# A change to a kernel

A Trainium2 kernel in raw Bass. Each change is traced through the code before it is run; then its result is given, and at the end why.

## The inputs

From the reference program:

~~~python
D_MODEL = 1024
BATCH = 1
SEQ = 512
DEPTH = 2
PLE_DIM = 256
HEAD_DIM = 64
SB_WIDTH = D_MODEL // 4
SB_HEADS = SB_WIDTH // HEAD_DIM
MLA_WIDTH = D_MODEL // 2
MLA_HEADS = MLA_WIDTH // HEAD_DIM
MLA_NOPE_DIM = 64
MLA_ROPE_DIM = 32
MLA_V_DIM = HEAD_DIM
MLA_Q_RANK = 384
MLA_KV_RANK = 256
CONV_WIDTH = D_MODEL // 4
CONV_K = 3
MIX_WIDTH = SB_WIDTH + MLA_WIDTH + CONV_WIDTH
IN_SIZES = (SB_WIDTH, SB_WIDTH, SB_WIDTH,
            MLA_Q_RANK, MLA_KV_RANK, MLA_ROPE_DIM,
            CONV_WIDTH, CONV_WIDTH, CONV_WIDTH)
IN_WIDTH = sum(IN_SIZES)
D_FF = 2816
Q_BLOCK = 128
ROPE_BASE = 10000.0
EPS = 1e-6
NEG_INF = -1e30
N_HEADS_A = 12
N_KV_A = 4
IDX_HEADS = 8
IDX_DIM = 64
IDX_ROPE_DIM = 32
TOPK_MAX = 256
DIL_PATTERNS = ((128, 1), (512, 4), (2048, 16))
HEADS_PER_DIL = 4
N_MEM_HEADS = 4
MEM_TOKENS = 256
D_FF_2 = ((8 * D_MODEL // 3 + 255) // 256) * 256
BLK = 128
ROPE_THETA = 10000.0
NEG = -1e30
A_IN = sum(A_SIZES)
B_IN = sum(B_SIZES)
def setup_inputs(seed=0):
    out = dict(first_inputs(seed))
    for name, value in second_inputs(seed + 1).items():
        if name != "x":
            out[name + "_2"] = value
    return out
def setup_inputs(seed=0):
    import zlib
    import numpy as np
    out = dict(_drawn_inputs(seed))
    spreads = {}
    factors = {'g_mla_q': 6.565,
     'g_mla_kv': 4.512,
     'g_ple_pre': 3.488,
     'l0_norm_mix_2': 7.922,
     'l0_norm_mem_2': 8.0,
     'l0_norm_ffn_2': 7.766,
     'l1_norm_mix_2': 8.0,
     'l1_norm_mem_2': 22.373,
     'l1_norm_ffn_2': 21.551}
    for name, (base, spread) in spreads.items():
        noise = np.random.default_rng([zlib.crc32(name.encode()), seed]).standard_normal(out[name].shape)
        drawn = base * np.exp(spread * noise) if base else spread * noise
        out[name] = __import__('jax').numpy.asarray(drawn.astype(out[name].dtype))
    for name, factor in factors.items():
        out[name] = (out[name] * factor).astype(out[name].dtype)
    return out
~~~

## The kernel

This version passes the check below. Parts that the changes do not touch are left out, as marked.

~~~python
from contextlib import ExitStack, contextmanager
import numpy as np
import concourse.bass as bass
from concourse import mybir
P = 128
D, S, DEPTH = 1024, 512, 2
KD = D // P
QB = S // P
PLE = 256
HD = 64
FF = 2816
KF = FF // P
QR, KVR = 384, 256
KQ, KKV = QR // P, KVR // P
MH, NOPE, ROPE = 8, 64, 32
MQ = NOPE + ROPE
SBH = 4
# ... lines 18 to 21 left out
EPS = 1e-6
# ... lines 23 to 29 left out
IN_A, IN_DSA, IN_DIL = 18, 18, 20
# ... lines 31 to 33 left out
V_MQ, V_MKV, V_CONV = 64, 67, 69
NV = V_CONV + 6
W_FFN0, W_MIX1, W_FFN1, W_FINAL, W_MEM0, W_MEM1, W_FIRST = range(0, 56, 8)
W_INV = 56
NW = W_INV + 3
C_ID, C_TRI, C_ONEN, C_PMLA, C_PFULL, C_PIDX = range(0, 6 * P, P)
# ... lines 40 to 45 stand in the diff
TWO_PI = 2.0 * np.pi
PI_A = float(np.float32(6.28125))
PI_B = float(int((TWO_PI - PI_A) * 2 ** 20) / 2 ** 20)
PI_C = float(TWO_PI - PI_A - PI_B)
ROUND = 12582912.0
class Counts:
# ... lines 52 to 60 left out
    def full(self, s, k=1):
        self.items[s.name] = self.items.get(s.name, 0) + k
        return self._value(s) + self.credit.get(s.name, 0)
    def room(self, s, k=1):
        self.items[s.name] = self.items.get(s.name, 0) + k
        return self._value(s)
    def now(self, s):
        return self._value(s) + self.credit.get(s.name, 0)
    @contextmanager
    def loop(self, n):
        self.calls += 1
        key = (str(self.e.engine), self.calls)
        self.e.nop(nofuse=True)
        with self.e.Fori(0, n) as i:
            before = dict(self.items)
            self.loops.append((i, self.trips.get(key, {})))
            yield i
            self.loops.pop()
        per = {s: v - before.get(s, 0) for s, v in self.items.items()}
        self.trips[key] = per
        for s, v in per.items():
            self.items[s] = before.get(s, 0) + n * v
def program(nc, A, trips):
# ... lines 84 to 90 left out
    def sb(name, shape, dt=F32, offset=None):
        n = int(np.prod(shape[1:])) * (2 if dt == BF16 else 4)
        o = region(-(-n // 32) * 32) if offset is None else offset
        return nc.alloc_sbuf_tensor_at(name, list(shape), dt, offset=o)
    KB = 1024
    X = sb("X", [P, KD, S])
    HH = sb("HH", [P, KD, S], F32R)
    HL = sb("HL", [P, KD, S], F32R)
    raw = sb("raw", [P, 2, TILES * P])
    WH = sb("WH", [P, 2, TILES * P], F32R)
    WL = sb("WL", [P, 2, TILES * P], F32R)
    RS = sb("RS", [P, S])
    RY = sb("RY", [P, S])
    YSS = sb("YSS", [P, S])
    XSS = YSS
    SQ = sb("SQ", [P, 2, S])
    T = sb("T", [P, 2, S])
    TLo = region(2 * KB)
    TL = sb("TL", [P, S], offset=TLo)
    Yo = region(16 * KB)
    Y = sb("Y", [P, KD, S], offset=Yo)
    GS, US = Y[:, 0:2], Y[:, 2:4]
    cf = sb("cf", [P, NC_F])
    mb = sb("mb", [P, NM], BF16)
    identb = sb("identb", [P, P], BF16)
    VALL = sb("VALL", [P, DEPTH * NV + NW])
    VL = sb("VL", [P, NV])
    tabM = sb("tabM", [P, 2, S])
    POS2 = sb("POS2", [P, S])
    zero = sb("zero", [P, 1])
    epsc, lnsc = sb("epsc", [P, 1]), sb("lnsc", [P, 1])
    stat = sb("stat", [P, 4, 4])
    top8 = sb("top8", [P, QB, 8])
    WIT = sb("WIT", [P, QB, IDXH])
# ... lines 125 to 127 left out
    PROJ = sb("PROJ", [P, 20, S], offset=ar)
    QM = sb("QM", [P, MH, S], offset=ar + 40 * KB)
    tabF = sb("tabF", [P, 2, S], offset=ar + 40 * KB)
    tabI = sb("tabI", [P, 2, S], offset=ar + 44 * KB)
    score = [sb(f"score{b}", [P, (b + 1) * P], offset=ar + 48 * KB + b * (b + 1) * 256) for b in range(QB)]
    SEL = [sb(f"SEL{b}", [P, (b + 1) * P], BF16, offset=ar + 53 * KB + b * (b + 1) * 128) for b in range(QB)]
    CH = sb("CH", [P, KQ + KKV, S], F32R, offset=ar + 56 * KB)
    CL = sb("CL", [P, KQ + KKV, S], F32R, offset=ar + 66 * KB)
    NH = sb("NH", [P, KD, MEM], F32R, offset=ar + 56 * KB)
# ... lines 137 to 143 stand in the diff
    PRAW = sb("PRAW", [P, 2, S], offset=ar + 48 * KB)
# ... lines 145 to 153 stand in the diff
    MS_Y, MS_X = PD[:, 0], PD[:, 1]
    credit = {}
    def sem(name, start=0):
        credit[name] = start
        return ctx.enter_context(nc.semaphore(name))
    landed = [sem("w_landed0"), sem("w_landed1")]
# ... lines 160 to 166 stand in the diff
    act_step = sem("act_step")
    x_ready = sem("x_ready")
    hh_ready, hl_ready = sem("hh_ready"), sem("hl_ready")
# ... lines 170 to 178 left out
    pj_done = sem("pj_done", 2)
    vt_ready, vt_done = sem("vt_ready"), sem("vt_done", 2)
    z_ready, zl_ready, zsp_ready, e_ready, w_ready = map(sem, ("z_ready", "zl_ready", "zsp_ready", "e_ready", "w_ready"))
    sbo_ready = sem("sbo_ready")
    cv_ready = sem("cv_ready")
# ... lines 184 to 190 stand in the diff
    key_shared = sem("key_shared")
    part_done = sem("part_done")
    lg_ready, lr_ready, lr_used = sem("lg_ready"), sem("lr_ready"), sem("lr_used", 2)
# ... lines 194 to 196 left out
    tab_arg, tab_ok = sem("tab_arg"), sem("tab_ok")
    out_done = sem("out_done")
    ident, tri, onen = cf[:, C_ID:C_ID + P], cf[:, C_TRI:C_TRI + P], cf[:, C_ONEN:C_ONEN + P]
# ... lines 200 to 205 stand in the diff
                n = (b + 1) * P
                q = QM[0:MQ, h, b * P:(b + 1) * P]
                yield h, q, [(PROJ[0:MQ, h, 0:n], mb[:, M_CAUSAL:M_CAUSAL + P], b * P, 0, n)], \
                    [VTM[:, j, h * HD:(h + 1) * HD] for j in range(b + 1)], slice(b * P, (b + 1) * P)
# ... lines 210 to 251 left out
    def row_width(row):
        return max(seg[-2] + seg[-1] for seg in row[2])
    def groups(values):
# ... lines 255 to 270 stand in the diff
            return [([KVM[:, 2 + c, b * P:(b + 1) * P] for b in range(MB)], VMEM[:, :, c * P:(c + 1) * P]) for c in range(2)]
        out = [([PROJ[:, 4 + c, b * P:(b + 1) * P] for b in range(QB)], VT[:, 0, :, c * P:(c + 1) * P]) for c in range(2)]
# ... lines 273 to 278 stand in the diff
    sb_bank = lambda b: (PA, PA, PB, PB)[b][:, b % 2, 0:S - b * P]
    block = ctx.enter_context(nc.Block())
    @block.sync
    def _(sp):
        n = Counts(sp, credit, trips)
        with n.loop(PIECES // 2) as i:
            for j in range(2):
                sp.wait_ge(w_split, n.room(w_split))
                sp.dma_start(raw[:, j], A["w"][bass.ds(2 * i + j, 1)].rearrange("a p n -> p (a n)")).then_inc(landed[j], 16)
        for k in range(KD):
            sp.wait_ge(yb_ready, DEPTH * KD + k + 1)
            sp.dma_start(A["out"][k], Y[:, k]).then_inc(out_done, 16)
        sp.wait_ge(out_done, 16 * KD)
    @block.gpsimd
    def _(pool):
        n = Counts(pool, credit, trips)
        pool.sem_inc(w_split, 2)
        pool.memset(zero[:], 0.0).then_inc(w_hi, 1)
        pool.wait_ge(w_hi, n.full(w_hi))
        pool.sem_inc(xs_used, 2)
# ... lines 299 to 305 left out
        def split_all(pieces, tiles=TILES):
# ... lines 307 to 309 left out
        def first_two_and_squares(tiles=TILES):
# ... lines 311 to 313 left out
        def sum_squares():
            for k in range(KD):
                pool.wait_ge(xs_ready, n.full(xs_ready))
                if k == 0:
                    ins = pool.tensor_tensor(XSS[:], SQ[:, 0], zero[:, 0:1].broadcast_to([P, S]), ALU.subtract)
                else:
                    ins = pool.tensor_tensor(XSS[:], XSS[:], SQ[:, k % 2], ALU.add)
# ... lines 321 to 350 left out
    def _(pe):
        n = Counts(pe, credit, trips)
        pe.sem_inc(piece_used, 2)
        def piece(slot, out, hi, lo, tiles, start=True, stop=True, cols=(0, P), first_tile=0, done=piece_used):
            for t in range(tiles):
                w = slice((first_tile + t) * P + cols[0], (first_tile + t) * P + cols[1])
                pe.matmul(out, WH[:, slot, w], hi[:, t], start=start and t == 0, stop=False)
                pe.matmul(out, WL[:, slot, w], hi[:, t], start=False, stop=False)
                mm = pe.matmul(out, WH[:, slot, w], lo[:, t], start=False, stop=stop and t == tiles - 1)
            if done is not None:
                mm.then_inc(done, 1)
        def first_pair(out0, out1):
            pe.wait_ge(w_split, n.full(w_split, 2))
            for k in range(KD):
# ... lines 365 to 367 left out
                for slot, out in enumerate((out0, out1)):
                    pe.matmul(out, WH[:, slot, w], HH[:, k], start=a, stop=False)
                    pe.matmul(out, WL[:, slot, w], HH[:, k], start=False, stop=False)
                    mm = pe.matmul(out, WH[:, slot, w], HL[:, k], start=False, stop=z)
# ... lines 372 to 407 left out
        def squares(k, width=S, out=MS_X):
            for i in range(k):
                pe.wait_ge(sq_ready, n.full(sq_ready))
                pe.matmul(out[:, 0:width], onen, SQ[:, i % 2, 0:width],
                          start=i == 0, stop=i == k - 1).then_inc(sq_used, 1)
        def project(pieces, rest=0):
            def pair(reused):
                for j in range(2):
                    if reused:
                        pe.wait_ge(pj_done, n.room(pj_done))
                    pe.wait_ge(w_split, n.full(w_split))
# ... lines 419 to 425 left out
        def to_tokens(which):
            pe.wait_ge(pj_done, n.now(pj_done))
            pe.wait_ge(rot_done, n.now(rot_done))
            pe.wait_ge(pt_done, n.now(pt_done))
            for v, (src, dst) in enumerate(v_list(which)):
                pe.wait_ge(vt_done, n.room(vt_done))
                bank = PC[:, v % 2]
# ... lines 433 to 445 stand in the diff
                pe.wait_ge(zsp_ready, n.full(zsp_ready))
                for k in range(b, QB):
                    o = sb_bank(b)[:, (k - b) * P:]
                    mm = pe.matmul(o, tri if k == b else onen, SBL[:, sb_at(k):sb_at(k) + sb_w(k)], start=False,
                                   stop=k == QB - 1, skip_group_check=True)
                mm.then_inc(e_ready, 1)
            def pv(h):
                pe.wait_ge(w_ready, w_base + QB * (h + 1))
                for b in range(QB):
                    o = PD[64 * (h % 2):64 * (h % 2) + 64, h // 2, b * P:S]
# ... lines 456 to 482 stand in the diff
            for v, (src, rows, tab, perm) in enumerate(rope_list(which)):
                pe.wait_ge(rot_done, n.room(rot_done))
                j = v % 2
                pe.matmul(PC[0:rows, j], cf[0:rows, perm:perm + rows], src[0:rows], start=True, stop=True).then_inc(rot_ready, 1)
        def attend(which):
            rows = RAN[which]()
            pe.wait_ge(rot_done, n.now(rot_done))
            pe.wait_ge(vt_done, n.now(vt_done))
            pe.wait_ge(ol_ready, n.now(ol_ready))
            exp_base, out_base = n.now(p_exp), n.now(ol_ready)
            turned = 0
            def scores(i):
                h, q, segs, values, cols = rows[i]
# ... lines 496 to 498 left out
                for seg in segs:
                    qa, key, mask, at_mask, at_key, w = (q, *seg) if q is not None else seg
                    mm = pe.matmul(bank[:, at_key:at_key + w], qa, key, start=at_key % S == 0, stop=mask is None, skip_group_check=True)
                    if mask is not None:
                        mm = pe.matmul(bank[:, at_mask:at_mask + mask.shape[-1]], identb[:], mask, start=False, stop=True,
# ... lines 504 to 514 left out
            def weigh(i):
                nonlocal weighed
                h, q, segs, values, cols = rows[i]
# ... lines 518 to 522 left out
                for b, v in enumerate(values):
                    mm = pe.matmul(o, v, slot(PRT, i, deep)[:, b * P:(b + 1) * P], start=b == 0, stop=b == len(values) - 1,
# ... lines 525 to 537 left out
        def out_projection(normed=True):
            pe.wait_ge(ol_ready, n.now(ol_ready))
            pe.wait_ge(pt_done, n.now(pt_done))
            with n.loop(KD // 2):
                for j in range(2):
                    output_room(normed)
                    pe.wait_ge(w_split, n.full(w_split))
# ... lines 545 to 547 left out
        def memory_heads():
            squares(KD, MEM, out=PB[:, 0])
            pe.wait_ge(ch_ready, n.full(ch_ready, KD))
            pe.wait_ge(cl_ready, n.full(cl_ready, KD))
            for c in range(4):
                pe.wait_ge(pj_done, n.room(pj_done))
# ... lines 554 to 568 stand in the diff
            pe.wait_ge(key_shared, n.full(key_shared))
            attend("mla")
            out_projection()
            ffn()
            n.full(x_ready, 2 * KD)
            pe.wait_ge(p_ready, n.full(p_ready, 2))
            pe.wait_ge(pj_done, n.now(pj_done))
            for m in range(KD):
                pe.wait_ge(pj_done, n.room(pj_done))
                if m % 4 == 0:
                    pe.wait_ge(w_split, n.full(w_split))
                piece(m // 4, PA[:, m % 2], PH, PL, 2, first_tile=2 * (m % 4), done=piece_used if m % 4 == 3 else part_done)
            pe.wait_ge(pj_done, n.now(pj_done))
# ... lines 582 to 585 left out
        for kind in ("dsa", "dil"):
# ... lines 587 to 609 left out
            else:
                pe.wait_ge(ol_ready, n.now(ol_ready))
                pe.wait_ge(pt_done, n.now(pt_done))
                with n.loop(KD // 4):
                    for j in range(4):
                        output_room(False)
                        if j % 2 == 0:
                            pe.wait_ge(w_split, n.full(w_split))
# ... lines 618 to 621 left out
    def _(act):
        n = Counts(act, credit, trips)
        def load(dst, src, s):
# ... lines 625 to 633 stand in the diff
        def tables_for(what):
            act.nop(nofuse=True)
            if what == LOG_EXP:
                act.preload_act_table_set(what)
            else:
                act.preload_act_table(what)
        def rstd(src, out, size, ready, extra=0.0, w=S):
            act.activation(TL[:, 0:w], src[:, 0:w], ACT.Ln, scale=-1.0 / size, bias=epsc[:, 0:1]).then_inc(act_step, 1)
            act.wait_ge(act_step, n.full(act_step))
            act.activation(out[:, 0:w], TL[:, 0:w], ACT.Exp, scale=-0.5, bias=0.0 if not extra else lnsc[:, 0:1]).then_inc(ready, 1)
        def pre_norm(gain, first=False, embedding=False):
            for k in range(KD):
                if not first:
                    act.wait_ge(x_ready, n.full(x_ready))
                if gain is not None:
                    act.activation(HH[:, k], X[:, k], ACT.Copy, scale=gain(k)).then_inc(hh_ready, 1)
                act.wait_ge(xs_used, n.room(xs_used))
                act.activation(SQ[:, k % 2], X[:, k], ACT.Square).then_inc(xs_ready, 1)
            if embedding:
                act.wait_ge(p_in, n.full(p_in, 16))
                act.activation(PH[:], PRAW[:], ACT.Copy).then_inc(p_ready, 1)
            act.wait_ge(xms_ready, n.full(xms_ready))
            rstd(MS_X, RS, D, rs_ready)
        def residual(gain, layer=None):
# ... lines 658 to 663 left out
        def squares(chunks, bank, size, out, extra=0.0, w=S):
            for k, c in enumerate(chunks):
                act.wait_ge(sq_used, n.room(sq_used))
                act.activation(SQ[:, k % 2, 0:w], c, ACT.Square).then_inc(sq_ready, 1)
            act.wait_ge(sq_used, n.now(sq_used))
            rstd(bank, out, size, rc_ready, extra, w)
        def ffn(normed=True):
            tables_for(ACT.Silu)
            with n.loop(KF // 2) as i:
                for j in range(2):
# ... lines 674 to 677 left out
                    act.activation(HIDH[:, bass.ds(2 * i + j, 1)].rearrange("p a n -> p (a n)"), US[:, j], ACT.Copy).then_inc(hidh_ready, 1)
# ... lines 679 to 686 left out
        def output(i, j, src, pieces):
            act.wait_ge(piece_used, n.full(piece_used, pieces))
            act.nop(nofuse=True)
            act.activation(Y[:, bass.ds(2 * i + j, 1)].rearrange("p a n -> p (a n)"), src, ACT.Copy)
            act.wait_ge(yss_step, n.room(yss_step))
            act.activation(SQ[:, j], src, ACT.Square).then_inc(ysq_ready, 1)
        def to_tokens(which):
            for v, (src, dst) in enumerate(v_list(which)):
                act.wait_ge(vt_ready, n.full(vt_ready))
                bank = PC[:, v % 2, 0:len(src) * P].rearrange("p (b c) -> p b c", c=P)
                act.activation(dst, bank, ACT.Copy).then_inc(vt_done, 1)
# ... lines 698 to 705 stand in the diff
                act.wait_ge(act_step, n.full(act_step))
                act.activation(e, e, ACT.Ln, bias=1.0).then_inc(zl_ready, 1)
            def weight(u):
                h, b = SB_UNITS[u]
                act.wait_ge(e_ready, n.full(e_ready))
# ... lines 711 to 721 stand in the diff
        def attend(which):
            rows = RAN[which]()
            used_base, turned = n.now(pv_done), 0
            deep, late = ring(which)
            for i in range(len(rows) + late + 1):
# ... lines 727 to 732 left out
                if 0 <= k < len(rows):
                    if k >= deep:
                        act.wait_ge(pv_done, used_base + k - deep + 1)
                    for g, m in groups(rows[k][3]):
                        act.wait_ge(pt_ready, n.full(pt_ready))
                        act.activation(slot(PRT, k, deep)[:, g * P:(g + m) * P], PC[:, turned % 2, 0:m * P], ACT.Copy).then_inc(pt_done, 1)
                        turned += 1
                if k > 0 and k % 8 == 0:
                    h = rows[k - 1][0]
                    act.wait_ge(pv_done, used_base + k)
                    act.activation(HH[:, O_AT[which] + h // 2], PD[:, (h // 2) % 2], ACT.Copy).then_inc(oh_ready, 1)
            n.full(pv_done, len(rows))
        def table(tab):
# ... lines 746 to 755 stand in the diff
            residual(lambda k: v_col(V_PRE_MIX + k))
# ... lines 757 to 770 stand in the diff
            with n.loop(KD // 2) as i:
                for j in range(2):
                    output(i, j, PC[:, j], 1)
            residual(lambda k: v_col(V_PRE2 + k))
# ... lines 775 to 779 left out
            with n.loop(KD // 2) as i:
                for j in range(2):
                    act.wait_ge(pj_done, n.full(pj_done))
                    act.activation(T[:, j], T[:, j], ACT.Sigmoid).then_inc(sg_ready, 1)
                    act.wait_ge(yb_ready, n.full(yb_ready))
                    act.wait_ge(yss_step, n.room(yss_step))
                    act.nop(nofuse=True)
                    act.activation(SQ[:, j], Y[:, bass.ds(2 * i + j, 1)].rearrange("p a n -> p (a n)"), ACT.Square).then_inc(ysq_ready, 1)
            tables_for(LOG_EXP)
            residual(lambda k: v_col(V_NEXT + k))
        for kind in ("dsa", "dil"):
# ... lines 791 to 816 left out
            act.wait_ge(piece_used, n.full(piece_used, KD if kind == "dsa" else KD // 2))
# ... lines 818 to 821 left out
    def _(dve):
        n = Counts(dve, credit, trips)
        for s in (yss_step, gu_free, pj_done, mla_done, rot_done, lr_used):
            dve.sem_inc(s, credit[s.name])
        dve.sem_inc(sq_used, 2)
        dve.sem_inc(pt_done, 2)
        def step(ins):
            ins.then_inc(dve_step, 1)
            dve.wait_ge(dve_step, n.full(dve_step))
        def low_part(k, gain):
            dve.wait_ge(hh_ready, n.full(hh_ready))
            dve.scalar_tensor_tensor(out=HL[:, k], in0=X[:, k], scalar=gain(k), in1=HH[:, k],
                                     op0=ALU.mult, op1=ALU.subtract).then_inc(hl_ready, 1)
# ... lines 835 to 853 stand in the diff
                    if per[j]:
                        dve.wait_ge(piece_used, n.full(piece_used, per[j]))
                    else:
                        dve.wait_ge(part_done, n.full(part_done))
                    x = X[:, bass.ds(2 * i + j, 1)].rearrange("p a n -> p (a n)")
                    dve.tensor_tensor(x, x, PC[:, j], ALU.add).then_inc(x_ready, 1)
# ... lines 860 to 865 left out
        def add_squares(j):
            dve.wait_ge(ysq_ready, n.full(ysq_ready))
            dve.tensor_tensor(YSS[:], YSS[:], SQ[:, j], ALU.add).then_inc(yss_step, 1)
            dve.wait_ge(yss_step, n.full(yss_step))
        def ffn(normed=True):
            dve.wait_ge(rs_ready, n.full(rs_ready))
            with n.loop(KF // 2) as i:
                for j in range(2):
                    dve.wait_ge(piece_used, n.full(piece_used))
                    dve.tensor_tensor(GS[:, j], PA[:, j], RS[:], ALU.mult).then_inc(gs_ready, 1)
                    dve.wait_ge(piece_used, n.full(piece_used))
                    dve.tensor_tensor(US[:, j], PB[:, j], RS[:], ALU.mult).then_inc(gu_free, 1)
                    dve.wait_ge(gu_free, n.full(gu_free))
                    dve.wait_ge(sg_ready, n.full(sg_ready))
                    dve.tensor_tensor(US[:, j], US[:, j], GS[:, j], ALU.mult).then_inc(hf_ready, 1)
# ... lines 881 to 887 left out
        def outputs():
            clear_sum()
            with n.loop(KD // 2):
                for j in range(2):
                    add_squares(j)
        def evacuate(first, count, scale=1.0):
# ... lines 894 to 899 stand in the diff
                first, count = 2, count - 2
            if count:
# ... lines 902 to 918 stand in the diff
        def low_of(src, c):
            dve.wait_ge(oh_ready, n.full(oh_ready))
# ... lines 921 to 927 stand in the diff
                step(dve.tensor_scalar(y, g, tap(2), None, ALU.mult))
# ... lines 929 to 936 stand in the diff
                j = v % 2
                dve.tensor_tensor(T[0:rows, j], PC[0:rows, j], tab[0:rows, 1], ALU.mult).then_inc(dve_step, 1)
                n.full(dve_step)
# ... lines 940 to 965 stand in the diff
            deep, late = ring(which)
            for i in range(len(rows) + late + 1):
                if i < len(rows):
                    dve.wait_ge(s_ready, n.full(s_ready))
                    dve.tensor_reduce(stat[:, i % deep, 0:1], score_bank(i, deep)[:, 0:row_width(rows[i])], AX.X, ALU.max,
                                      negate=True).then_inc(nm_ready, 1)
                if 1 <= i <= len(rows):
# ... lines 973 to 975 left out
                    dve.tensor_scalar(p, p, st[:, 2:3], None, ALU.mult).then_inc(p_norm, 1)
# ... lines 977 to 979 left out
        def select():
            for i in range((QB - 1) * IDXH):
# ... lines 982 to 984 left out
                if h == 0:
                    ins = dve.tensor_scalar(score[b][:], T[:, i % 2, 0:w], WIT[:, b, h:h + 1], None, ALU.mult)
                else:
                    ins = dve.scalar_tensor_tensor(out=score[b][:], in0=T[:, i % 2, 0:w], scalar=WIT[:, b, h:h + 1],
# ... lines 989 to 995 left out
            for turn_ in range(TOPK // 8):
                for b in range(1, QB):
                    dve.max(top8[:, b], score[b][:]).then_inc(dve_step, 1)
                dve.wait_ge(dve_step, n.full(dve_step, QB - 1))
                for b in range(1, QB):
                    dve.match_replace(score[b][:], top8[:, b], score[b][:], TAKEN).then_inc(dve_step, 1)
                dve.wait_ge(dve_step, n.full(dve_step, QB - 1))
            for b in range(1, QB):
                dve.tensor_scalar(SEL[b][:], score[b][:], TAKEN / 2, NEG, ALU.is_gt, ALU.mult).then_inc(sel_ready, 1)
        def table(pos, inv, tab):
            x, y = T[:, 0], T[:, 1]
            for t, (quarter, shift) in enumerate(((0.25, np.pi / 2), (0.0, 0.0))):
                step(dve.tensor_scalar(x, pos[:], w_col(W_INV + inv), None, ALU.mult))
                step(dve.tensor_scalar(y, x, 1.0 / TWO_PI, quarter, ALU.mult, ALU.add))
                step(dve.tensor_scalar(y, y, ROUND, None, ALU.add))
                step(dve.tensor_scalar(y, y, ROUND, None, ALU.subtract))
                for part in (PI_A, PI_B, PI_C):
                    step(dve.scalar_tensor_tensor(out=x, in0=y, scalar=-part, in1=x, op0=ALU.mult, op1=ALU.add))
# ... lines 1014 to 1031 stand in the diff
            dve.tensor_scalar(VL[:, 0:16], VALL[:, bass.ds(layer * NV, 16)], 0.5, None, ALU.mult)
            dve.tensor_scalar(VL[:, 16:], VALL[:, bass.ds(layer * NV + 16, NV - 16)], 1.0, None, ALU.mult).then_inc(vec_ok, 1)
            dve.wait_ge(vec_ok, n.full(vec_ok))
# ... lines 1035 to 1045 stand in the diff
            n.full(piece_used, KD)
            outputs()
            residual(V_POST_MIX, lambda k: v_col(V_PRE2 + k))
            ffn()
            residual(V_POST2, lambda k: v_col(V_PRE_PLE + k))
# ... lines 1051 to 1053 left out
            for m in range(KD):
                done = piece_used if m % 4 == 3 else part_done
                dve.wait_ge(done, n.full(done))
                dve.tensor_copy(PROJ[:, m], PA[:, m % 2]).then_inc(pj_done, 1)
            dve.wait_ge(rs_ready, n.full(rs_ready))
            clear_sum()
            n.full(pj_done, KD)
# ... lines 1061 to 1066 stand in the diff
            for j in range(2):
                gated(j, PB[:, j], Y[:, j], PROJ[:, j])
            with n.loop(KD // 2 - 1) as i:
                for j in range(2):
                    m = bass.ds(2 * i + (2 + j), 1)
                    gated(j, PA[:, j], Y[:, m].rearrange("p a n -> p (a n)"), PROJ[:, m].rearrange("p a n -> p (a n)"))
            residual(V_POST_PLE, lambda k: v_col(V_NEXT + k))
        for kind in ("dsa", "dil"):
# ... lines 1075 to 1082 left out
            for k in range(KD):
                dve.wait_ge(ch_ready, n.full(ch_ready))
# ... lines 1085 to 1103 left out
def constants():
    cf = np.zeros((P, NC_F), np.float32)
# ... lines 1106 to 1126 left out
def tiles(w, m, width=P):
    return w[:, m * P:m * P + width].reshape(-1, P, width).transpose(1, 0, 2)
def weight_stream(a):
    out = np.zeros((PIECES, P, TILES, P), np.float32)
    at = 0
    def put(*parts):
        nonlocal at
        t = 0
        for w in parts:
            out[at, :, t:t + w.shape[1], :w.shape[2]] = w
            t += w.shape[1]
        at += 1
    def ffn(gate, up, down):
        for m in range(KF):
            put(tiles(gate, m))
            put(tiles(up, m))
        for m in range(KD):
            t = tiles(down, m)
            for q in range(3):
                put(t[:, 8 * q:8 * q + DOWN[q]])
# ... lines 1147 to 1158 stand in the diff
        t[:, :, NOPE:MQ] = tiles(w[:, kv:], 0, ROPE)
        put(t)
        uq, ukv = a["w_mla_uq"][l], a["w_mla_ukv"][l]
        for h in range(MH):
# ... lines 1163 to 1173 left out
    cols = np.concatenate([np.arange(h * HD, (h + 1) * HD) for h in order])
# ... lines 1175 to 1202 left out
def vectors(a, inv):
    cols = lambda g: np.asarray(g).reshape(-1, P).T
# ... lines 1205 to 1213 left out
def lay_out(a):
    chunks = lambda x: np.ascontiguousarray(x.T.reshape(-1, P, x.shape[0]).transpose(1, 0, 2))
    cf, inv, masks = constants()
# ... lines 1217 to 1221 left out
def build(nc, arrays, trips):
    A = {k: nc.dram_tensor(f"in_{k}", v.shape, mybir.dt.from_np(v.dtype), kind="ExternalInput").ap() for k, v in arrays.items()}
    A["out"] = nc.dram_tensor("out_0", (KD, P, S), F32, kind="ExternalOutput").ap()
# ... lines 1225 to 1236 left out
~~~

## The check

Each version is built for the chip and then run in the instruction-level simulator with its race detector on. The run must end, and the outputs must be finite and agree with the reference within bounds. A version can fail by a data race, a semaphore race, a deadlock, NaN or inf, wrong values, a read of memory that it has not written, or a refusal by the build. The simulator fills memory that was never written with NaN and refuses most reads of bytes that still belong to an earlier tile.

## Change 1, to the kernel above

~~~diff
--- before.py
+++ after.py
@@ -40,6 +40,7 @@
 NC_F = 6 * P
 M_CAUSAL, M_STRICT, M_DIL16, M_BAND = 0, P, 2 * P, 3 * P
 NM = 3 * P + QB * S
+X_LOADS = KD + 2
 F32, F32R, BF16, I32 = mybir.dt.float32, mybir.dt.float32r, mybir.dt.bfloat16, mybir.dt.int32
 ALU, ACT, AX = mybir.AluOpType, mybir.ActivationFunctionType, mybir.AxisListType
 LOG_EXP = "natural_log_exp_and_others"
@@ -137,7 +138,7 @@
     NL = sb("NL", [P, KD, MEM], F32R, offset=ar + 64 * KB)
     KVM = sb("KVM", [P, 4, MEM], offset=ar + 72 * KB)
     VT = sb("VT", [P, 3, QB, 4 * HD], offset=ar + 76 * KB)
-    VTM = VT[:, 0:2].rearrange("p a b c -> p (a b c)").rearrange("p (b c) -> p b c", b=QB)
+    VTM = VT[:, 1:3].rearrange("p a b c -> p (a b c)").rearrange("p (b c) -> p b c", b=QB)
     VMEM = sb("VMEM", [P, MB, 4 * HD], offset=TLo)
     PH = sb("PH", [P, 2, S], F32R, offset=ar + 40 * KB)
     PL = sb("PL", [P, 2, S], F32R, offset=ar + 44 * KB)
@@ -145,9 +146,9 @@
     NRAW = sb("NRAW", [P, KD, MEM], offset=Yo)
     PR = sb("PR", [P, 2, 2 * S], offset=Yo)
     PRT = sb("PRT", [P, 2, 2 * S], offset=Yo + 8 * KB)
-    SBE = sb("SBE", [P, 2, S], offset=Yo)
-    SBL = sb("SBL", [P, 10 * P], offset=Yo + 4 * KB)
-    SBW = sb("SBW", [P, 10 * P], offset=Yo + 9 * KB)
+    SBE = sb("SBE", [P, 3, S], offset=Yo)
+    SBL = sb("SBL", [P, 10 * P], offset=Yo + 6 * KB)
+    SBW = sb("SBW", [P, 10 * P], offset=Yo + 11 * KB)
     MRAW = sb("MRAW", [P, NM], offset=ar)
     POSI = sb("POSI", [P, 2, S], I32, offset=ar + 20 * KB)
     PA, PB, PC, PD = (ctx.enter_context(nc.psum_tensor(f"ps{x}", [P, 2, S], F32)) for x in "ABCD")
@@ -160,7 +161,7 @@
     w_hi = sem("w_hi")
     w_split = sem("w_split", 2)
     piece_used = sem("piece_used", 2)
-    consts_in = sem("consts_in")
+    x_in, consts_in = sem("x_in"), sem("consts_in")
     consts_ok = sem("consts_ok")
     vec_ok = sem("vec_ok")
     dve_step = sem("dve_step")
@@ -184,7 +185,7 @@
     oh_ready, ol_ready = sem("oh_ready"), sem("ol_ready")
     ch_ready, cl_ready = sem("ch_ready"), sem("cl_ready")
     rc_ready = sem("rc_ready")
-    mla_done = sem("mla_done", 2)
+    mla_done = sem("mla_done", 1)
     rot_ready, rot_done = sem("rot_ready"), sem("rot_done", 2)
     s_ready, nm_ready, p_exp, p_norm, pt_ready, pv_done = map(sem, ("s_ready", "nm_ready", "p_exp", "p_norm", "pt_ready", "pv_done"))
     pt_done = sem("pt_done", 2)
@@ -200,6 +201,7 @@
     W_AT = DEPTH * NV
     w_col = lambda c: VALL[:, W_AT + c:W_AT + c + 1]
     v_col = lambda c: VL[:, c:c + 1]
+    C_CONV, C_SQ, C_SK, C_SV, C_CQ, C_KR = 0, 8, 10, 12, 14, 19
     def mla_rows():
         for h in range(MH):
             for b in range(QB):
@@ -255,16 +257,16 @@
         return [(g, min(4, len(values) - g)) for g in range(0, len(values), 4)]
     def rope_list(which):
         if which == "mla":
-            return [(PROJ[:, 17], P, tabM, C_PMLA)] + [(QM[:, h], MQ, tabM, C_PMLA) for h in range(MH)]
+            return [(PROJ[:, C_KR], P, tabM, C_PMLA)] + [(QM[:, h], MQ, tabM, C_PMLA) for h in range(MH)]
         if which == "dsa":
             return [(PROJ[:, c], P, tabI, C_PIDX) for c in range(10, 15)] + \
                 [(PROJ[:, c], P, tabF, C_PFULL) for c in range(8)]
         return [(PROJ[:, 6 * g + c], P, tabF, C_PFULL) for g in range(3) for c in range(4)]
     def v_list(which):
         if which == "sb":
-            return [([PROJ[:, 4 + c, b * P:(b + 1) * P] for b in range(QB)], VT[:, 0, :, c * P:(c + 1) * P]) for c in range(2)]
+            return [([PROJ[:, C_SV + c, b * P:(b + 1) * P] for b in range(QB)], VT[:, 0, :, c * P:(c + 1) * P]) for c in range(2)]
         if which == "mla":
-            return [([PROJ[:, 8 + c, b * P:(b + 1) * P] for b in range(QB)], VTM[:, :, c * P:(c + 1) * P]) for c in range(4)]
+            return [([PROJ[:, C_SV + c, b * P:(b + 1) * P] for b in range(QB)], VTM[:, :, c * P:(c + 1) * P]) for c in range(4)]
         if which == "dsa":
             return [([PROJ[:, 8 + c, b * P:(b + 1) * P] for b in range(QB)], VT[:, 0, :, c * P:(c + 1) * P]) for c in range(2)]
         if which == "mem":
@@ -273,6 +275,7 @@
         for g in (1, 2):
             out += [([PROJ[:, 6 * g + 4 + c, b::QB] for b in range(QB)], VT[:, g, :, c * P:(c + 1) * P]) for c in range(2)]
         return out
+    LATE = 2
     SB_UNITS = [(h, b) for h in range(SBH) for b in reversed(range(QB))]
     sb_w = lambda b: S - b * P
     sb_at = lambda b: sum(S - x * P for x in range(b))
@@ -433,13 +436,16 @@
                 for b, s in enumerate(src):
                     t = pe.transpose(bank[:, b * P:(b + 1) * P], s, ident)
                 t.then_inc(vt_ready, 1)
-        def stick_breaking():
+        def latent_norm():
+            squares(KQ, out=PB[:, 0])
+            squares(KKV, out=PB[:, 1])
+        def stick_breaking_and_latent_heads():
             def z(u):
                 h, b = SB_UNITS[u]
                 r = slice(64 * (h % 2), 64 * (h % 2) + 64)
                 if u >= QB:
                     pe.wait_ge(w_ready, w_base + u - QB + 1)
-                pe.matmul(sb_bank(b), PROJ[r, 2 + h // 2, b * P:(b + 1) * P], PROJ[r, h // 2, b * P:S], start=True, stop=False)
+                pe.matmul(sb_bank(b), PROJ[r, C_SK + h // 2, b * P:(b + 1) * P], PROJ[r, C_SQ + h // 2, b * P:S], start=True, stop=False)
                 pe.matmul(sb_bank(b)[:, 0:P], identb[:], mb[:, M_STRICT:M_STRICT + P], start=False, stop=True).then_inc(z_ready, 1)
             def r(u):
                 h, b = SB_UNITS[u]
@@ -456,27 +462,28 @@
                     mm = pe.matmul(o, VT[:, 0, b, h * HD:(h + 1) * HD], SBW[:, sb_at(b):sb_at(b) + sb_w(b)],
                                    start=b == 0, stop=b == QB - 1, skip_group_check=True)
                 mm.then_inc(sbo_ready, 1)
+            def latent_head(m):
+                if m == 0:
+                    pe.wait_ge(ch_ready, n.full(ch_ready, KQ + KKV))
+                    pe.wait_ge(cl_ready, n.full(cl_ready, KQ + KKV))
+                pe.wait_ge(mla_done, n.room(mla_done))
+                pe.wait_ge(w_split, n.full(w_split))
+                piece(m % 2, PC[0:MQ, 0], CH, CL, KQ, cols=(0, MQ), done=None)
+                piece(m % 2, PC[:, 1], CH[:, KQ:], CL[:, KQ:], KKV, first_tile=KQ)
             w_base = n.now(w_ready)
+            pe.wait_ge(rc_ready, n.full(rc_ready, 2))
             pe.wait_ge(vt_done, n.now(vt_done))
-            for u in range(len(SB_UNITS) + 1):
+            for u in range(len(SB_UNITS) + LATE):
                 if u < len(SB_UNITS):
                     z(u)
-                if u > 0:
-                    r(u - 1)
-                    if u % QB == 0:
-                        pv(u // QB - 1)
+                if u >= LATE:
+                    r(u - LATE)
+                if u % 2 == 1 and u // 2 < MH:
+                    latent_head(u // 2)
+                if u >= LATE + 1 and (u - LATE) % QB == 0:
+                    pv((u - LATE) // QB - 1)
+            pv(SBH - 1)
             n.full(w_ready, len(SB_UNITS))
-        def mla_heads():
-            squares(KQ, out=PB[:, 0])
-            squares(KKV, out=PB[:, 1])
-            pe.wait_ge(ch_ready, n.full(ch_ready, KQ + KKV))
-            pe.wait_ge(cl_ready, n.full(cl_ready, KQ + KKV))
-            with n.loop(MH // 2):
-                for j in range(2):
-                    pe.wait_ge(mla_done, n.room(mla_done))
-                    pe.wait_ge(w_split, n.full(w_split))
-                    piece(j, PA[0:MQ, j], CH, CL, KQ, cols=(0, MQ), done=None)
-                    piece(j, PC[:, j], CH[:, KQ:], CL[:, KQ:], KKV, first_tile=KQ)
         def turn(which):
             pe.wait_ge(vt_done, n.now(vt_done))
             pe.wait_ge(pt_done, n.now(pt_done))
@@ -554,15 +561,15 @@
                 pe.wait_ge(w_split, n.full(w_split))
                 piece(c % 2, PA[:, c % 2, 0:MEM], NH, NL, KD)
             to_tokens("mem")
-        pe.wait_ge(consts_ok, 1)
+        pe.wait_ge(x_in, 16 * X_LOADS)
         with n.loop(DEPTH):
             ffn()
             n.full(x_ready, KD)
             project(IN_A)
             to_tokens("sb")
-            stick_breaking()
+            latent_norm()
+            stick_breaking_and_latent_heads()
             n.full(ol_ready, 4)
-            mla_heads()
             pe.wait_ge(mla_done, n.now(mla_done))
             turn("mla")
             to_tokens("mla")
@@ -625,9 +632,10 @@
             act.dma_start(dst, src).then_inc(s, 16)
         act.sem_inc(ysq_ready, 2)
         act.sem_inc(vt_done, 2)
-        load(X[:], A["x"], consts_in)
-        load(VALL[:], A["vec"], consts_in)
-        load(cf[:], A["cf"], consts_in)
+        for k in range(KD):
+            load(X[:, k], A["x"][:, k], x_in)
+        load(VALL[:], A["vec"], x_in)
+        load(cf[:], A["cf"], x_in)
         load(MRAW[:], A["mask"], consts_in)
         load(POSI[:, 0], A["pos"], consts_in)
         load(POSI[:, 1], A["pos2"], consts_in)
@@ -698,8 +706,10 @@
         def stick_breaking():
             def log1p(u):
                 h, b = SB_UNITS[u]
-                e = SBE[:, u % 2, 0:sb_w(b)]
+                e = SBE[:, u % 3, 0:sb_w(b)]
                 act.wait_ge(z_ready, n.full(z_ready))
+                if u >= 3:
+                    act.wait_ge(zsp_ready, sp_base + u - 2)
                 act.activation(e, sb_bank(b), ACT.Abs).then_inc(act_step, 1)
                 act.wait_ge(act_step, n.full(act_step))
                 act.activation(e, e, ACT.Exp, scale=-1.0).then_inc(act_step, 1)
@@ -711,11 +721,13 @@
                 if u >= QB and u % QB == 0:
                     act.wait_ge(sbo_ready, n.full(sbo_ready))
                 act.activation(SBW[:, sb_at(b):sb_at(b) + sb_w(b)], sb_bank(b), ACT.Exp).then_inc(w_ready, 1)
-            for u in range(len(SB_UNITS) + 1):
+            sp_base = n.now(zsp_ready)
+            for u in range(len(SB_UNITS) + LATE):
                 if u < len(SB_UNITS):
                     log1p(u)
-                if u > 0:
-                    weight(u - 1)
+                if u >= LATE:
+                    weight(u - LATE)
+            n.full(zsp_ready, len(SB_UNITS))
             act.wait_ge(sbo_ready, n.full(sbo_ready))
             for c in range(2):
                 act.activation(HH[:, c], PD[:, c], ACT.Copy).then_inc(oh_ready, 1)
@@ -746,10 +758,10 @@
             for t in range(2):
                 act.wait_ge(tab_arg, n.full(tab_arg))
                 act.activation(tab[:, t], tab[:, t], ACT.Sin).then_inc(tab_ok, 1)
+        act.wait_ge(x_in, 16 * X_LOADS)
         act.wait_ge(consts_ok, 1)
+        pre_norm(lambda k: w_col(W_FIRST + k), first=True)
         table(tabM)
-        tables_for(LOG_EXP)
-        pre_norm(lambda k: w_col(W_FIRST + k), first=True)
         with n.loop(DEPTH) as layer:
             act.wait_ge(vec_ok, n.full(vec_ok))
             ffn()
@@ -757,14 +769,14 @@
             n.full(piece_used, IN_A)
             act.wait_ge(pj_done, n.full(pj_done, IN_A))
             to_tokens("sb")
-            stick_breaking()
+            squares([PROJ[:, C_CQ + c] for c in range(KQ)], PB[:, 0], QR, RY, extra=1.0)
+            squares([PROJ[:, C_CQ + KQ + c] for c in range(KKV)], PB[:, 1], KVR, YSS)
+            for c in range(KQ + KKV):
+                act.activation(CH[:, c], PROJ[:, C_CQ + c], ACT.Copy, scale=v_col(V_MQ + c)).then_inc(ch_ready, 1)
             for c in range(2):
                 act.wait_ge(cv_ready, n.full(cv_ready))
                 act.activation(HH[:, 6 + c], T[:, c], ACT.Copy).then_inc(oh_ready, 1)
-            squares([PROJ[:, 12 + c] for c in range(KQ)], PB[:, 0], QR, RY, extra=1.0)
-            squares([PROJ[:, 15 + c] for c in range(KKV)], PB[:, 1], KVR, YSS)
-            for c in range(KQ + KKV):
-                act.activation(CH[:, c], PROJ[:, 12 + c], ACT.Copy, scale=v_col(V_MQ + c)).then_inc(ch_ready, 1)
+            stick_breaking()
             n.full(piece_used, MH)
             to_tokens("mla")
             attend("mla")
@@ -835,19 +847,19 @@
             n.full(hl_ready)
         def residual(post, gain):
             dve.wait_ge(ry_ready, n.full(ry_ready))
-            for k in range(KD + 2):
+            for k in range(KD + 1):
                 if k < KD:
                     if k >= 2:
-                        dve.wait_ge(x_ready, n.now(x_ready))
+                        dve.wait_ge(x_ready, n.now(x_ready) - 1)
                     dve.scalar_tensor_tensor(out=T[:, k % 2], in0=Y[:, k], scalar=v_col(post + k), in1=RY[:],
                                              op0=ALU.mult, op1=ALU.mult).then_inc(dve_step, 1)
                     n.full(dve_step)
-                if 1 <= k <= KD:
-                    dve.wait_ge(dve_step, n.now(dve_step) - (1 if k < KD else 0))
-                    dve.tensor_tensor(X[:, k - 1], X[:, k - 1], T[:, (k - 1) % 2], ALU.add).then_inc(x_ready, 1)
+                if k > 0:
+                    low_part(k - 1, gain)
+                if k < KD:
+                    dve.wait_ge(dve_step, n.now(dve_step))
+                    dve.tensor_tensor(X[:, k], X[:, k], T[:, k % 2], ALU.add).then_inc(x_ready, 1)
                     n.full(x_ready)
-                if k > 1:
-                    low_part(k - 2, gain)
         def plain_residual(per, gain):
             with n.loop(KD // 2) as i:
                 for j in range(2):
@@ -894,6 +906,7 @@
             def chunk(j, out, src):
                 dve.wait_ge(piece_used, n.full(piece_used))
                 dve.scalar_tensor_tensor(out=out, in0=src, scalar=scale, in1=RS[:], op0=ALU.mult, op1=ALU.mult).then_inc(pj_done, 1)
+                n.full(pj_done)
             if first == 0:
                 for j in range(2):
                     chunk(j, PROJ[:, j], PB[:, j])
@@ -902,17 +915,26 @@
                 with n.loop(count // 2) as i:
                     for j in range(2):
                         chunk(j, PROJ[:, bass.ds(2 * i + (first + j), 1)].rearrange("p a n -> p (a n)"), PA[:, j])
-        def stick_breaking():
+        def stick_breaking_and_latent_heads():
             def softplus(u):
                 h, b = SB_UNITS[u]
                 dve.wait_ge(zl_ready, n.full(zl_ready))
                 if u >= QB and u % QB == 0:
                     dve.wait_ge(e_ready, e_base + u)
                 dve.scalar_tensor_tensor(out=SBL[:, sb_at(b):sb_at(b) + sb_w(b)], in0=sb_bank(b), scalar=0.0,
-                                         in1=SBE[:, u % 2, 0:sb_w(b)], op0=ALU.max, op1=ALU.add).then_inc(zsp_ready, 1)
+                                         in1=SBE[:, u % 3, 0:sb_w(b)], op0=ALU.max, op1=ALU.add).then_inc(zsp_ready, 1)
+            def latent_head(m):
+                dve.wait_ge(piece_used, n.full(piece_used))
+                dve.tensor_tensor(QM[0:MQ, m], PC[0:MQ, 0], RY[0:MQ], ALU.mult)
+                dve.tensor_tensor(PROJ[0:NOPE, m], PC[0:NOPE, 1], YSS[0:NOPE], ALU.mult)
+                dve.tensor_tensor(PROJ[64 * (m % 2):64 * (m % 2) + HD, C_SV + m // 2], PC[NOPE:P, 1], YSS[NOPE:P],
+                                  ALU.mult).then_inc(mla_done, 1)
+                n.full(mla_done)
             e_base = n.now(e_ready)
             for u in range(len(SB_UNITS)):
                 softplus(u)
+                if u % 2 == 1:
+                    latent_head(u // 2)
             n.full(e_ready, len(SB_UNITS))
             for c in range(2):
                 low_of(PD[:, c], c)
@@ -921,7 +943,8 @@
             dve.tensor_tensor(HL[:, c], src, HH[:, c], ALU.subtract).then_inc(ol_ready, 1)
         def convolution():
             for c in range(2):
-                b, g, h = PROJ[:, 6 + c], PROJ[:, 8 + c], PROJ[:, 10 + c]
+                b, g, h = PROJ[:, C_CONV + c], PROJ[:, C_CONV + 2 + c], PROJ[:, C_CONV + 4 + c]
+                dve.wait_ge(pj_done, n.now(pj_done))
                 y = T[:, c]
                 tap = lambda k: v_col(V_CONV + 2 * k + c)
                 step(dve.tensor_tensor(g, g, h, ALU.mult))
@@ -929,8 +952,6 @@
                 step(dve.scalar_tensor_tensor(out=y[:, 1:], in0=g[:, :S - 1], scalar=tap(1), in1=y[:, 1:], op0=ALU.mult, op1=ALU.add))
                 step(dve.scalar_tensor_tensor(out=y[:, 2:], in0=g[:, :S - 2], scalar=tap(0), in1=y[:, 2:], op0=ALU.mult, op1=ALU.add))
                 dve.tensor_tensor(y, y, b, ALU.mult).then_inc(cv_ready, 1)
-            for c in range(2):
-                low_of(T[:, c], 6 + c)
         def turn(which):
             for v, (src, rows, tab, perm) in enumerate(rope_list(which)):
                 dve.wait_ge(rot_ready, n.full(rot_ready))
@@ -940,26 +961,19 @@
                 step(dve.tensor_tensor(src[0:rows], src[0:rows], tab[0:rows, 0], ALU.mult))
                 dve.tensor_tensor(src[0:rows], src[0:rows], T[0:rows, j], ALU.add).then_inc(rot_done, 1)
                 n.full(rot_done)
-        def mla_heads():
+        def latent_norm():
             dve.wait_ge(rc_ready, n.full(rc_ready, 2))
             for c in range(KQ + KKV):
                 dve.wait_ge(ch_ready, n.full(ch_ready))
-                dve.scalar_tensor_tensor(out=CL[:, c], in0=PROJ[:, 12 + c], scalar=v_col(V_MQ + c), in1=CH[:, c],
+                dve.scalar_tensor_tensor(out=CL[:, c], in0=PROJ[:, C_CQ + c], scalar=v_col(V_MQ + c), in1=CH[:, c],
                                          op0=ALU.mult, op1=ALU.subtract).then_inc(cl_ready, 1)
-            with n.loop(MH // 2) as i:
-                for j in range(2):
-                    dve.wait_ge(piece_used, n.full(piece_used))
-                    m = bass.ds(2 * i + j, 1)
-                    one = lambda t, r, mm: t[r, mm].rearrange("p a n -> p (a n)")
-                    dve.tensor_tensor(one(QM, slice(0, MQ), m), PA[0:MQ, j], RY[0:MQ], ALU.mult)
-                    dve.tensor_tensor(one(PROJ, slice(0, NOPE), m), PC[0:NOPE, j], YSS[0:NOPE], ALU.mult)
-                    dve.tensor_tensor(one(PROJ, slice(64 * j, 64 * j + HD), bass.ds(i + 8, 1)), PC[NOPE:P, j], YSS[NOPE:P], ALU.mult).then_inc(mla_done, 1)
-            n.full(mla_done, MH)
+            for c in range(2):
+                low_of(T[:, c], 6 + c)
         def share_key():
             dve.wait_ge(rot_done, n.now(rot_done))
             dve.wait_ge(mla_done, n.now(mla_done))
             for h in range(MH):
-                ins = dve.tensor_copy(PROJ[NOPE:MQ, h], PROJ[NOPE:MQ, 17])
+                ins = dve.tensor_copy(PROJ[NOPE:MQ, h], PROJ[NOPE:MQ, C_KR])
             ins.then_inc(key_shared, 1)
         def attend(which):
             rows = RAN[which]()
@@ -1014,18 +1028,19 @@
                 step(dve.tensor_scalar(x, x, float(shift), 3.14159250, ALU.add, ALU.min))
                 dve.tensor_scalar(tab[:, t], x, -3.14159250, None, ALU.max).then_inc(tab_arg, 1)
                 dve.wait_ge(tab_arg, n.full(tab_arg))
-        dve.wait_ge(consts_in, 16 * 6)
-        for ins in (dve.memset(epsc[:], EPS), dve.memset(lnsc[:], float(np.log(MQ ** -0.5))),
+        dve.memset(epsc[:], EPS).then_inc(consts_ok, 1)
+        dve.wait_ge(x_in, 16 * X_LOADS)
+        for k in range(KD):
+            low_part(k, lambda k: w_col(W_FIRST + k))
+        dve.wait_ge(consts_in, 16 * 3)
+        for ins in (dve.memset(lnsc[:], float(np.log(MQ ** -0.5))),
                     dve.tensor_copy(mb[:], MRAW[:]), dve.tensor_copy(identb[:], ident),
                     dve.tensor_copy(POS2[:], POSI[:, 1]), dve.tensor_copy(RY[:], POSI[:, 0])):
             ins.then_inc(dve_step, 1)
             n.full(dve_step)
         dve.wait_ge(dve_step, n.now(dve_step))
-        dve.sem_inc(consts_ok, 1)
         table(RY, 0, tabM)
         dve.wait_ge(tab_ok, n.full(tab_ok, 2))
-        for k in range(KD):
-            low_part(k, lambda k: w_col(W_FIRST + k))
         with n.loop(DEPTH) as layer:
             dve.wait_ge(hl_ready, n.now(hl_ready))
             dve.nop(nofuse=True)
@@ -1035,11 +1050,12 @@
             ffn()
             residual(V_POST1, lambda k: v_col(V_PRE_MIX + k))
             dve.wait_ge(rs_ready, n.full(rs_ready))
-            evacuate(0, 2, HD ** -0.5)
-            evacuate(2, IN_A - 2)
-            stick_breaking()
+            evacuate(C_CONV, 6)
             convolution()
-            mla_heads()
+            evacuate(C_SQ, 2, HD ** -0.5)
+            evacuate(C_SK, IN_A - 8)
+            latent_norm()
+            stick_breaking_and_latent_heads()
             turn("mla")
             share_key()
             attend("mla")
@@ -1061,6 +1077,7 @@
             def gated(j, src, y, proj):
                 dve.wait_ge(piece_used, n.full(piece_used))
                 dve.tensor_tensor(T[:, j], src, RS[:], ALU.mult).then_inc(pj_done, 1)
+                n.full(pj_done)
                 dve.wait_ge(sg_ready, n.full(sg_ready))
                 dve.tensor_tensor(y, T[:, j], proj, ALU.mult).then_inc(yb_ready, 1)
                 add_squares(j)
@@ -1147,12 +1164,12 @@
     for l in range(DEPTH):
         ffn(a["w1_gate"][l], a["w1_up"][l], a["w1_down"][l])
         w = a["w_in"][l]
-        for m in (0, 1, 2, 3, 4, 5):
-            put(tiles(w, m))
         kv = 768 + QR + KVR
         cv = kv + ROPE
         for m in range(6):
             put(tiles(w[:, cv:], m))
+        for m in range(6):
+            put(tiles(w, m))
         for m in range(5):
             put(tiles(w[:, 768:], m))
         t = np.zeros((P, TILES, P), np.float32)
~~~

### Trace

1. Hunks in order.
- `X_LOADS = KD + 2` = 10.
- `VTM` moves to `VT[:, 1:3]`.
- `SBE` gets 3 slots; `SBL` and `SBW` move.
- New semaphore `x_in`; `mla_done` credit 2 to 1.
- PROJ columns become `C_CONV`=0, `C_SQ`=8, `C_SK`=10, `C_SV`=12, `C_CQ`=14, `C_KR`=19.
- `LATE = 2`.
- PE: `latent_norm`, then stick-breaking interleaved with latent heads on PC[:, 0] and PC[:, 1]; PE starts on `x_in`.
- ACT: split loads, SBE wait, `pre_norm` before `table`, squares and CH before stick-breaking.
- DVE: `residual` reordered, `pj_done` counted, convolution early, heads interleaved, constants split.
- Host: convolution tiles first in the weight stream.

2. Space. SBE is 3×2 KB = 0..6 KB of Y, SBL 5 KB = 6..11, SBW 5 KB = 11..16. Y has 16 KB, so they abut exactly. VT holds three 4 KB slots; VTM takes slots 1 and 2. `to_tokens("mla")` writes VTM before `attend` reads it under that name.

3. Do stream and columns agree? The host puts 6 convolution tiles, 6 q/k/v tiles, 5 latent, 1 key. DVE runs `evacuate(0, 6)`: PROJ 0, 1 from PB, then 2..5 from PA; `evacuate(8, 2, HD ** -0.5)` gives 8, 9; `evacuate(10, 10)` gives 10..19. That is 18 = IN_A, with the scale on q only. Convolution reads b, g, h at 0+c, 2+c, 4+c, matching the old 6, 8, 10 relation.

4. Does convolution read before its inputs land? A same-engine read-after-write on VectorE needs a semaphore, as the Trainium skill's Vector engine page says. `dve.wait_ge(pj_done, n.now(pj_done))` supplies it, with `n.full(pj_done)` now inside `chunk`. Per layer the printed DVE counts are 18 + 8 + 8 (`gated`), matching the printed increments. Lines 1051 to 1053 are left out.

5. T after convolution. ACT copies T to HH[6+c] after `cv_ready`; `low_of(T[:, c], 6 + c)` in `latent_norm` waits `oh_ready`. The next T writer is `turn("mla")`, later on DVE. ACT emits `oh_ready` in the order 6, 7, 0, 1 and DVE consumes it in that order. HH[6] is overwritten only after ACT's `n.full(pj_done, IN_A)`, when projection matmuls are done.

6. Are PB and PC free? `to_tokens` waits all `pj_done`, so PB is evacuated before squares write it. z(0) has b=3, bank PB[:, 1], which held the KKV squares; `pe.wait_ge(rc_ready, n.full(rc_ready, 2))` precedes it. PC held transposes; `vt_done` precedes the heads. Credit 1 makes head 1 wait for DVE's head 0, whose increment sits on the third and last reader of PC. DVE itself posts `credit[s.name]` = 1, and the final waits are for 8+1 per first layer.

7. PROJ overwrites. Head m writes PROJ[0:64, m], columns 0..7: convolution data, finished on DVE, plus unused 6 and 7. It writes half of column 12 + m//2, i.e. 12..15. Columns 12, 13 were transposed before (PE waits `vt_done`, and DVE waits that head's `piece_used`). Columns 14, 15 are raw latents: ACT has read them (`ch_ready`) and DVE has computed CL; PE's head 0 waits for 5 `cl_ready`, so `piece_used` orders the write. Columns 8..11, which z still reads, and 19 remain intact. QM begins 40 KB after PROJ, just past 20 columns.

8. Deadlock by hand. PE u=0: z(0); u=1: z(1), head 0; u=2: z(2), r(0). ACT runs log1p(0), log1p(1), then log1p(2) with weight(0). DVE runs softplus 0, 1, head 0. z(4) waits weight(0), available after r(0).
At PE u=5: z(5), r(3), head 2. DVE softplus(4) waits `e_ready` ≥ base+4, so r(3), issued before head 2. Head 2 needs DVE head 1, after softplus(3). No cycle.
At u=6: z(6) needs weight(2), ACT trip 4; r(4) needs softplus(4); pv(0) needs weights 0..3, ACT trip 5. ACT trip 6 runs log1p(6), then weight(4) waits `sbo_ready` from pv(0). z(8) waits weight(4). All are met.

9. Middle and last. u=9: z(9) needs weight(5), ACT trip 7; r(7) releases softplus(8). u=10: r(8), then pv(1), needing weight(7) from trip 9; weight(8) in trip 10 follows. u=14 issues pv(2). u=17 issues r(15), then the extra `pv(SBH - 1)` waits weight(15) from ACT trip 17. Four pv, and ACT waits at units 4, 8, 12 plus the final one: four.

10. SBE reuse. log1p(u) writes slot u%3 last read by softplus(u-3). The wait `sp_base + u - 2` is exactly that softplus's increment. log1p(3) needs 1: softplus(0), independent of anything later. ACT counts 16 afterward, so layer two's base is right. SBL for unit 4 waits r(0..3); SBW for unit 4 waits pv(0). Both are closed.

11. `residual`. At k, k adds have been counted; `now - 1` requires adds 0..k-2, the last reader of T[:, k%2]. `low_part(k - 1)` waits `hh_ready`, which ACT gives after `x_ready` for add k-1, already issued. The add waits `dve_step` for the T write. k=8 runs only `low_part(7)`. No blocking order appears.

12. Startup. Ten loads raise `x_in` to 160; every user waits for all 160, not an intermediate count, as the DMA page requires. `consts_in` keeps mask, pos, pos2: 48. ACT's `rstd` needs epsc: `consts_ok` follows its memset. Could PE read `identb` or `mb` too early, its `consts_ok` wait being gone? First use is in z, after `pj_done` from DVE evacuations that follow `dve.wait_ge(dve_step, n.now(dve_step))`. lnsc is read by ACT after `pj_done` too. MRAW and POSI share the arena with later data, but ACT enters the layer after `vec_ok`, later than the copies.

13. ACT order at start: `pre_norm` needs sums and PE, and PE's first pair needs `hl_ready`, given by DVE before it waits for `consts_in` or Sin. `table` follows on both. The removed `tables_for(LOG_EXP)` leaves Ln without an explicit preload; the ScalarE page says the compiler back end places a needed load, and `table` shows no preload for Sin either. The Pool lines 299 to 305 are left out; nothing printed shows a dependence on old counts.

14. Weighing. No fault follows from the printed lines. The riskiest new access is DVE's head write into PROJ 12..15 while stick-breaking runs; head 0's `cl_ready` and `vt_done` waits on PE, then `piece_used` on DVE, close it. The forecast is a pass, with residual doubt over left-out Pool and counter lines.

Verdict before the run: it passes the check (chance of passing: 80 in 100).

### Result

The version passed the check.

## Why change 1 passed

A near version failed with a data race:

~~~text
RaceCondition: Single-core race (core 0)
READ(PROJ_77) without proper synchronization with prior op WRITE(PROJ_77) which is DVE instruction #707, but this READ is only synchronized with DVE instructions through #706.
Prior Instruction I-9118 : DVE TensorScalarPtr out=[dt.float32@PROJ_77_set:R[DVE_tmp_9116][[10240, 128], [1, 512]]] in=[dt.float32@psA_set:[[1024, 128], [1, 512]], 1, dt.float32@RS_55_set:[[512, 128], [1, 512]]] op0=AluOpType.mult reverse0=False op1=AluOpType.mult reverse1=False apply_transpose=False is_tensor_scalar_addr=False is_scalar_tensor_tensor=True is_tensor_tensor_scan=False negate_second_output=False  update:S[pj_done]++1
[cut]
~~~

From that version to this one:

~~~diff
--- before.py
+++ after.py
@@ -1078,4 +1078,5 @@
                 dve.wait_ge(piece_used, n.full(piece_used))
                 dve.tensor_tensor(T[:, j], src, RS[:], ALU.mult).then_inc(pj_done, 1)
+                n.full(pj_done)
                 dve.wait_ge(sg_ready, n.full(sg_ready))
                 dve.tensor_tensor(y, T[:, j], proj, ALU.mult).then_inc(yb_ready, 1)
~~~

The place most easily broken is the new early read in `convolution`. VectorE has just written PROJ through `chunk`, and `dve.wait_ge(pj_done, n.now(pj_done))` must cover those writes. The deciding rule comes from the Trainium skill's Vector engine page: a same-engine read-after-write needs a semaphore. The race detector enforces it.

`n.now` is only as good as the count. DVE raises `pj_done` 34 times per layer: 18 chunks, 8 copies, 8 in `gated` (2 plus 3 trips of 2). With the credit of 2, the second layer's wait is for 2 + 34 + 6 = 42, which the sixth convolution chunk reaches.

The near version lacks only `n.full(pj_done)` in `gated`. Its count per layer is 26, so the second-layer wait is for 2 + 26 + 6 = 34, while the semaphore already stands at 36. The wait then holds nothing.

The message fits: the write is a DVE operation from psA and RS into PROJ at a register offset with `update:S[pj_done]++1`, as the loop in `evacuate` emits, and the read is ordered only through #706, one short of #707. The reader is cut off; it is likely `g` or `h` of the convolution, in the second layer.

On a chip. No chip run of this version is shown, and a pass in the simulator leaves that open.

The trace in hindsight. The forecast was right. Step 4 decided it: it named the same-engine rule, the wait, the `n.full(pj_done)` in `chunk`, and counted 18 + 8 + 8. The recount gives 34 per layer. It did not work out the second-layer wait value, 42, nor say that the line added in `gated` is what makes it so; step 14 ranked the head writes as riskier.

Steps 4 and 13 rest partly on left-out lines: 1051 to 1053, and PE's waits in `first_pair`. The pass settles, for the simulator, the doubts over the Pool lines and the removed preload.

To carry over. When a wait is built from a running count of increments, check that each increment of that semaphore by the engine, in every part of the loop body, is counted, and work out the wait value for the second trip.
